# A change to a kernel

A Trainium2 kernel in Tile. Each change is traced through the code before it is run; then its result is given, and at the end why.

## The inputs

From the reference program:

~~~python
D_MODEL = 2048
BATCH = 1
SEQ = 256
DEPTH = 1
CTX_LEN = 256
GRID_W = 64
HG_HEADS = 8
HG_KEY_DIM = 128
HG_VAL_DIM = 128
HG_KEY_WIDTH = HG_HEADS * HG_KEY_DIM
HG_WIDTH = HG_HEADS * HG_VAL_DIM
CONV_CH = D_MODEL - HG_WIDTH
CONV_GROUPS = 8
CONV_WIDTH = 31
CHUNK = 64
D_FF = 5632
FFN_CONV = 3
N_MOD = 6
EPS = 1e-6
LN_EPS = 1e-5
IN_SIZES = (HG_KEY_WIDTH, HG_KEY_WIDTH, HG_KEY_WIDTH, HG_WIDTH, HG_WIDTH, CONV_CH, CONV_CH)
IN_COLS = sum(IN_SIZES)
kernel_name = "hgrn2_conformer_hybrid_dit"
_drawn_inputs = setup_inputs
def setup_inputs(seed: int = 0) -> dict:
    key = jax.random.key(seed)
    ks = jax.random.split(key, 20)
    nrm = lambda k, shape, s: jax.random.normal(k, shape, jnp.float32) * s
    D = D_MODEL
    return {
        "x": nrm(ks[0], (BATCH, SEQ, D), 1.0),
        "c": nrm(ks[1], (BATCH, D), 1.0),
        "ctx": nrm(ks[2], (BATCH, CTX_LEN, D), 1.0),
        "c_ctx": nrm(ks[3], (D,), 1.0),
        "w_mod": nrm(ks[4], (DEPTH, D, N_MOD * D), 0.5 * D ** -0.5),
        "b_mod": nrm(ks[5], (DEPTH, N_MOD * D), 0.02),
        "norm_w": 1.0 + nrm(ks[6], (DEPTH, 4, D), 0.02),
        "w_in": nrm(ks[7], (DEPTH, D, IN_COLS), D ** -0.5),
        "lb_logits": nrm(ks[8], (2, DEPTH, HG_KEY_WIDTH), 1.0),
        "hg_norm_w": 1.0 + nrm(ks[9], (DEPTH, HG_VAL_DIM), 0.02),
        "conv_w": nrm(ks[10], (DEPTH, CONV_WIDTH, CONV_CH), CONV_WIDTH ** -0.5),
        "conv_b": nrm(ks[11], (DEPTH, CONV_CH), 0.02),
        "conv_ln_w": 1.0 + nrm(ks[12], (DEPTH, CONV_CH), 0.02),
        "conv_ln_b": nrm(ks[13], (DEPTH, CONV_CH), 0.02),
        "w_out": nrm(ks[14], (DEPTH, D, D), D ** -0.5),
        "ffn_up": nrm(ks[15], (DEPTH, D, 2 * D_FF), D ** -0.5),
        "ffn_conv_w": nrm(ks[16], (DEPTH, FFN_CONV, FFN_CONV, D_FF), (FFN_CONV * FFN_CONV) ** -0.5),
        "ffn_conv_b": nrm(ks[17], (DEPTH, D_FF), 0.02),
        "ffn_down": nrm(ks[18], (DEPTH, D_FF, D), D_FF ** -0.5),
    }
def setup_inputs(seed=0):
    import zlib
    import numpy as np
    out = dict(_drawn_inputs(seed))
    spreads = {}
    factors = {'ctx': 8.0,
     'c_ctx': 8.0,
     'norm_w': 4.092,
     'hg_norm_w': 22.574,
     'conv_b': 35.286,
     'conv_ln_w': 64.0,
     'conv_ln_b': 64.0,
     'ffn_conv_b': 8.0}
    for name, (base, spread) in spreads.items():
        noise = np.random.default_rng([zlib.crc32(name.encode()), seed]).standard_normal(out[name].shape)
        drawn = base * np.exp(spread * noise) if base else spread * noise
        out[name] = __import__('jax').numpy.asarray(drawn.astype(out[name].dtype))
    for name, factor in factors.items():
        out[name] = (out[name] * factor).astype(out[name].dtype)
    return out
~~~

## The kernel

This version passes the check below. Parts that the changes do not touch are left out, as marked.

~~~python
import numpy as np
import concourse.bacc as bacc
import concourse.bass as bass
import concourse.tile as tile
from concourse import mybir
from concourse.bass_utils import run_bass_kernel_spmd
F32 = mybir.dt.float32
F32R = mybir.dt.float32r
U8 = mybir.dt.uint8
ALU = mybir.AluOpType
AF = mybir.ActivationFunctionType
PSUM = bass.MemoryType.PSUM
P = 128
D = 2048
SEQ = 256
DEPTH = 1
HEADS = 8
HW = 1024
CONVW = 31
DFF = 5632
NFF = DFF // P
KB = D // P
EPS = 1e-6
LN_EPS = 1e-5
TAP = 0.65
ET = mybir.EngineType
P0_ROW = 1
P0_PRIO = 300
P0_X, P0_C = 0, 0
P0_E = 1, 1, 2
GEMV_N = 1
GEMV_CAP = 3
ACT_M = 64
GEMV_H = {"ff": 2, "fb": 0, "q": 1, "b": 1, "a": 0}
GEMV_G = 0.2
GEMV_W = 0.7
WARM2 = 22
G_HEADS = 6
H2_J = 2
P0_ENG = {ET.PE, ET.SP}
Y_DG, Y_CR, Y_CX, Y_O, Y_OT, Y_CT = 18, 7, 6, 2.5, 7, 9
Y_GT, Y_NORM = {2: 14, 3: 14, 4: 5, 5: 5}, 4
WBUF = 2048 + 64
WIDE, NARROW = (0, 0), (16, 16)
LEVELS = (1, 2, 4, 8, 16, 32, 64)
_PCOLS = [
    ("cT", KB),
    ("ccT", KB),
    ("lb", 2 * DEPTH * HEADS),
    ("bmod", 6 * KB),
    ("nw", 4 * KB),
    ("cw", HEADS * CONVW),
    ("cb", HEADS),
    ("lnw", HEADS),
    ("lnb", HEADS),
    ("hgw", 1),
    ("fcw", NFF * 9),
    ("fcb", NFF),
]
_POFF = {}
_n = 0
for _name, _w in _PCOLS:
    _POFF[_name] = (_n, _n + _w)
    _n += _w
NPAR = _n
def _ap(t, off, dims):
    return bass.AP(t.tensor, t.offset + off, [list(t.ap[0])] + [list(d) for d in dims])
class _H2:
    def __init__(self, k, wo, x1):
        self.k, self.nc, self.wo, self.x1 = k, k.nc, wo, x1
        self.ps, self.ht = {}, {}
    def transpose(self, tb, q, dg, bank):
        ps = self.ps[tb, q] = bank("x2T")
        for j in range(4):
            kb = q * 4 + j
            self.nc.tensor.matmul(ps[:, j * P:(j + 1) * P], self.x1[:, tb, kb * P:(kb + 1) * P], dg, start=True,
                                  stop=True)
    def modulate(self, tb, q, act, js=range(4)):
        ps = self.ps[tb, q]
        if 0 in js:
            self.ht[tb, q] = self.wo.tile([P, 4, P], F32, tag="ht2", name="ht2", bufs=3)
        ht = self.ht[tb, q]
        for j in js:
            kb = q * 4 + j
            pv = ps[:, j * P:(j + 1) * P]
            sc, sh = self.k.mc[:, 2, kb:kb + 1], self.k.mc[:, 1, kb:kb + 1]
            if act:
                self.nc.scalar.activation(ht[:, j, :], pv, AF.Identity, scale=sc, bias=sh)
            else:
                self.nc.vector.tensor_scalar(ht[:, j, :], pv, sc, sh, op0=ALU.mult, op1=ALU.add)
    def part(self, i, tb, q):
        return self.k.h2[:, q * 4:(q + 1) * 4, i, tb * P:(tb + 1) * P]
    def hi(self, tb, q):
        self.nc.scalar.copy(self.part(0, tb, q), self.ht[tb, q])
    def lo(self, tb, q):
        self.nc.vector.tensor_sub(self.part(1, tb, q), self.ht.pop((tb, q)), self.part(0, tb, q).bitcast(F32))
class _Kernel:
    def __init__(self, tc, a):
        self.tc = tc
        self.nc = tc.nc
        self.a = a
        self.tasks = {}
        self.due = 0
        self.ms = None
    def raw_tile(self, src, prio=600):
        with self.tc.high_priority(prio):
            raw = self.stg.tile([P, 2048], F32, tag="raw", name="raw", bufs=3)
            self.nc.sync.dma_start(raw, src)
        return raw
    def wtile(self, i, prio=600, hi=None, lo=None):
        src, (oh, ol) = self.srcs[i], self.places[i]
        raw = self.raws.pop(0) if self.raws else self.raw_tile(src, prio)
        with self.tc.high_priority(prio):
            if hi is None:
                hi = self.stg.tile([P, WBUF], F32R, tag="whi", name="whi", bufs=3)[:, oh:oh + 2048]
            self.nc.scalar.copy(hi, raw)
            if lo is None:
                lo = self.stg.tile([P, WBUF], F32R, tag="wlo", name="wlo", bufs=3)[:, ol:ol + 2048]
            self.nc.vector.tensor_sub(lo, raw, hi.bitcast(F32))
        return hi, lo
    def start_stream(self, srcs, places):
        self.srcs = srcs
        self.places = places
        self.raws = []
        self.room = []
        self.pos = 0
        self.nxt = None
        self.prio = 600
    def take(self, ahead=True):
        cur = self.nxt if self.nxt is not None else self.wtile(self.pos)
        self.pos += 1
        self.nxt = None
        if ahead:
            self.stage()
        return cur
    def stage(self):
        room = self.room.pop(0) if self.room else (None, None)
        if self.pos < len(self.srcs):
            self.nxt = self.wtile(self.pos, self.prio, *room)
    def spawn(self, kind, gen):
        old = self.tasks.pop(kind, None)
        if old is not None:
            for _ in old[1]:
                pass
        self.tasks[kind] = [next(gen), gen]
    def tick(self, us):
        for kind in list(self.tasks):
            t = self.tasks[kind]
            t[0] -= us
            while t[0] <= 0:
                w = next(t[1], None)
                if w is None:
                    del self.tasks[kind]
                    break
                t[0] += w
    def finish(self, *kinds):
        for kind in kinds:
            if kind in self.tasks:
                for _ in self.tasks.pop(kind)[1]:
                    pass
    def mm3_w(self, out, hi, lo, xh, xl, kb, start, stop):
        nc = self.nc
        wh = hi[:, kb * P:(kb + 1) * P]
        wl = lo[:, kb * P:(kb + 1) * P]
        nc.tensor.matmul(out, wh, xh, start=start, stop=False)
        nc.tensor.matmul(out, wh, xl, start=False, stop=False)
        nc.tensor.matmul(out, wl, xh, start=False, stop=stop)
    def mm3_x(self, out, hi, lo, xh, xl, kb, start, stop, w=512, tick=True):
        nc = self.nc
        wh = hi[:, kb * w:(kb + 1) * w]
        wl = lo[:, kb * w:(kb + 1) * w]
        nc.tensor.matmul(out, xh, wh, start=start, stop=False)
        nc.tensor.matmul(out, xh, wl, start=False, stop=False)
        nc.tensor.matmul(out, xl, wh, start=False, stop=stop)
        if tick:
            self.tick(w * 3 / 2400)
    def keep_warm(self, n, out, w, x):
        for _ in range(n):
            self.nc.tensor.matmul(out, w, x, start=True, stop=True)
    def mm_tile(self, name="mm"):
        return self.pmm.tile([P, 512], F32, tag="mm", name=name)
    def ax_tile(self, name="ax"):
        return self.pax.tile([P, 512], F32, tag="ax", name=name)
    def par(self, name, i=0, n=1):
        o = _POFF[name][0]
        return self.params[:, o + i:o + i + n]
    def rsqrt(self, out, t):
        self.nc.gpsimd.tensor_tensor(out, t, self.mhalf[:, :out.shape[-1]], op=ALU.pow)
    def order(self, engines=None):
        if self.ms is not None:
            self.ms.__exit__(None, None, None)
        self.ms = None
        if engines:
            self.ms = self.tc.manual_schedule(engines=engines)
            self.ms.__enter__()
    def run(self):
        tc, nc, a = self.tc, self.nc, self.a
        def enter(**kw):
            p = tc.tile_pool(**kw)
            return p, p.__enter__()
        def leave(p):
            p.__exit__(None, None, None)
# ... lines 203 to 208 left out
        self.gemv_list = [(s, kb) for s in (2, 3, 4) for kb in range(KB)]
        win = lambda i, h: a["win"][i, h]
        srcs = []
        for h in range(HEADS):
# ... lines 213 to 221 left out
        self.x0 = self.gp.tile([P, 4, 512], F32, tag="x0", name="x0")
        self.big0 = self.gp.tile([P, 4, 512], F32, name="big0")
        self.big = self.gp.tile([P, 2, 4, 512], F32, tag="big", name="big")
        flat = lambda i: (self.big[:, i - 1] if i else self.big0).rearrange("p b c -> p (b c)")
        self.oT = flat(1).rearrange("p (h t) -> p h t", h=HEADS)
        self.yc = flat(2).rearrange("p (h t) -> p h t", h=HEADS)
        self.new_gacc = lambda: flat(0)
        hTp, self.hTp = enter(name="hTp", bufs=1, side="right")
        self.hT = self.hTp.tile([P, KB, 2, 512], F32R, name="hT")
# ... lines 231 to 253 left out
        self.y_hi = yt.tile([P, KB, SEQ], F32R, name="y_hi")
        y_lo = yt.tile([P, KB - HEADS, SEQ], F32R, name="y_lo")
        y_lo2 = self.gp.tile([P, HEADS, SEQ], F32R, tag="x0", name="y_lo2")
        self.y_lo = [(y_lo2[:, kb, :] if kb < HEADS else y_lo[:, kb - HEADS, :]) for kb in range(KB)]
        for kb in list(range(HEADS, KB)) + list(range(G_HEADS)):
# ... lines 259 to 265 left out
        h2p, h2 = enter(name="h2p", bufs=1, side="right")
        self.h2 = h2.tile([P, KB, 2, SEQ], F32R, name="h2")
        wop, wo = enter(name="wo", bufs=1)
        self.phase2(wo)
        leave(wop)
        leave(ytp)
# ... lines 272 to 274 left out
        self.hid_hi = hid.tile([P, NFF, SEQ], F32R, name="hid_hi")
        self.hid_lo = hid.tile([P, NFF, SEQ], F32R, name="hid_lo")
# ... lines 277 to 289 left out
    def consts(self):
        nc, a, cst = self.nc, self.a, self.cst
        self.params = cst.tile([P, NPAR], F32, name="params")
        nc.sync.dma_start(self.params, a["params"])
        self.ident = cst.tile([P, P], F32, name="ident")
        self.masks = cst.tile([P, 5, 32], U8, name="masks")
        self.onecol = cst.tile([P, 1], F32, name="onecol")
        nc.gpsimd.memset(self.onecol, 1.0)
        self.mhalf = cst.tile([P, 2], F32, name="mhalf")
# ... lines 299 to 301 left out
        mx = cst.tile([P, n], F32, name="lbmx")
# ... lines 303 to 305 left out
        ex = cst.tile([P, DEPTH, n], F32, name="lbex")
# ... lines 307 to 309 left out
        sm = cst.tile([P, n], F32, name="lbsm")
# ... lines 311 to 317 left out
        cum = cst.tile([P, n], F32, name="lbcum")
# ... lines 319 to 321 left out
        self.lb = cst.tile([P, n], F32, name="lbv")
        nc.vector.tensor_sub(self.lb, cum, ex[:, 0, :])
        self.oml = cst.tile([P, n], F32, name="oml")
        nc.vector.tensor_scalar(self.oml, self.lb, -1.0, 1.0, op0=ALU.mult, op1=ALU.add)
        o = _POFF["cT"][0]
        cc = self.params[:, o:o + 2 * KB]
        self.cs = cst.tile([P, 2 * KB], F32, name="cs")
        nc.scalar.activation(self.cs, cc, AF.Sigmoid)
        nc.vector.tensor_mul(self.cs, cc, self.cs)
        self.bsc1 = cst.tile([P, KB], F32, name="bsc1")
        nc.vector.tensor_scalar_add(self.bsc1, self.par("bmod", KB, KB), 1.0)
        self.ab = cst.tile([P, 2, KB, 2], F32, name="ab")
        self.mc = cst.tile([P, 4, KB], F32, name="mc")
    def late_consts(self):
        self.nc.sync.dma_start(self.ident, self.a["ident"])
    def load_masks(self, p0):
        nc, a = self.nc, self.a
        nm = 5 * 32
        mk = p0.tile([P, nm], F32, tag="mk", name="mk")
        nc.sync.dma_start(mk, a["masks"])
        nc.vector.tensor_copy(self.masks.rearrange("p l s -> p (l s)"), mk)
    def phase0(self, p0, px, srcs):
        nc, a = self.nc, self.a
        x0, big = self.x0, self.big
        rstd = p0.tile([P, 4], F32, name="rstd0")
        def load_x(b):
            src = a["x"] if b < 2 else a["ctx"]
            rows = src[0, (b % 2) * P:(b % 2 + 1) * P, :]
            nc.sync.dma_start(x0[:, b, :], rows[:, 0:512])
            nc.sync.dma_start(self.big0[:, b, :], rows[:, 512:1024])
            nc.sync.dma_start(big[:, :, b, :], rows[:, 1024:].rearrange("p (n c) -> p n c", n=2))
        sums = {}
        def square_x(b, i):
            if i == 0:
                sums[b] = self.sm.tile([P, 5], F32, tag="ss5", name="ss5", bufs=4)
            ss = sums[b][:, i:i + 1]
            src = (x0[:, b, :], self.big0[:, b, :], big[:, :, b, :])[i]
            if i == 0 and b:
                junk = p0.tile([P, 512], mybir.dt.bfloat16, tag="mkv", name="junkv")
                nc.vector.scalar_tensor_tensor(junk, src, 1.0 / D, src, op0=ALU.mult, op1=ALU.mult, accum_out=ss)
            else:
                junk = p0.tile([P, 2, 512], mybir.dt.bfloat16, tag="mk", name="junk")
                nc.scalar.activation(junk if i == 2 else junk[:, 0, :], src, AF.Square, scale=D ** -0.5, accum_out=ss)
        def factor_x(b):
            ss = sums[b]
            nc.vector.tensor_scalar(ss[:, 3:4], ss[:, 0:1], ss[:, 1:2], EPS, op0=ALU.add, op1=ALU.add)
            nc.vector.tensor_add(ss[:, 4:5], ss[:, 3:4], ss[:, 2:3])
            self.rsqrt(rstd[:, b:b + 1], ss[:, 4:5])
        def scale_x(b, i):
            x = (x0[:, b, :], self.big0[:, b, :], big[:, :, b, :])[i]
            nc.vector.tensor_scalar_mul(x, x, rstd[:, b:b + 1])
        self.nt = 0
        vps = [self.mm_tile("v") for _ in range(4)]
        vw = self.vx.tile([P, 2, 2, 1024], F32R, tag="vx", name="vw")
        rows = {}
        vt = p0.tile([P, 4, 256], F32, name="vt")
        cz = p0.tile([P, KB, 32], F32, name="cz")
# ... lines 379 to 381 left out
        def gemv_row(q, t):
            if t == 0:
                rows[q] = px.tile([P, 512], F32, tag="row", name="row", bufs=P0_ROW)
            tag, n = (("raw", 3), ("whi", 3), ("wlo", 3))[self.nt % 3]
            self.nt += 1
            w = self.stg.tile([P, 2048 if tag == "raw" else WBUF], F32, tag=tag, name="mraw", bufs=n)[:, 0:2048]
# ... lines 388 to 391 left out
            if t == 3:
                r = p0.tile([P, 512], F32, tag="rows", name="rows")
# ... lines 394 to 396 left out
        def columns(q):
# ... lines 398 to 400 left out
            cv = self.sm.tile([P, 2, 2, 2], F32, tag="cv", name="cv", bufs=2)
            nc.vector.reduce_sum(cv, col.rearrange("p (s j g c) -> p s j c g", s=2, j=2, g=4)[:, :, :, 0:2, :],
                                 axis=mybir.AxisListType.X)
            A = self.ab[:, 1, q * 2:(q + 1) * 2, :]
            B = self.ab[:, 0, q * 2:(q + 1) * 2, :]
# ... lines 406 to 412 left out
        def transpose_x(q):
            for kb in (2 * q, 2 * q + 1):
                tps[kb] = self.ax_tile("xT")
                n, o = divmod(kb * P, 512)
                for b in range(4):
                    src = (x0, self.big0, big[:, 0], big[:, 1])[n][:, b, o:o + P]
                    nc.tensor.transpose(tps[kb][:, b * P:(b + 1) * P], src, self.ident)
        def make_h(q):
            for kb in (2 * q, 2 * q + 1):
                tp = tps.pop(kb)
                ht = p0.tile([P, 512], F32, tag="ht", name="ht", bufs=2)
                for i in range(2):
                    sl = slice(i * 256, (i + 1) * 256)
                    nc.scalar.activation(ht[:, sl], tp[:, sl], AF.Identity, scale=self.ab[:, 1, kb, i:i + 1],
                                         bias=self.ab[:, 0, kb, i:i + 1])
                self.split(self.hT_hi[:, kb, :], self.hT_lo[:, kb, :], ht)
        def v_raw(n, q):
            raw = p0.tile([P, 1024], F32, tag="vraw", name="vraw", bufs=2)
            nc.sync.dma_start(raw, a["wv"][n, q // 2][:, (q % 2) * 1024:(q % 2 + 1) * 1024])
            return raw
        def v_load(n, q):
            self.split(vw[:, n, 0, :], vw[:, n, 1, :], v_raw(n, q))
        def v_part(n, q, ps, b, start, stop):
            for k2 in range(2):
                kb = 2 * q + k2
                self.mm3_x(ps, vw[:, n, 0, :], vw[:, n, 1, :], self.hT_hi[:, kb, b * P:(b + 1) * P],
                           self.hT_lo[:, kb, b * P:(b + 1) * P], k2, start and k2 == 0, stop and k2 == 1)
        def v0(q, b):
            v_part(0, q, vps[b], b, q == 0, q == 7)
        def v1(q, b):
            ps = self.ax_tile("v1")
            v_part(1, q, ps, b, True, True)
            if q:
                v1_add(q, b, ps)
            return ps
        def v1_add(q, b, ps):
            acc = x0[:, b, :]
            if q > 1:
                nc.vector.tensor_add(acc, ps, acc)
                return
            for old, new, sl in ((acc[:, 0:256], acc[:, 0:256], slice(0, 256)),
                                 (vt[:, b, :], vt[:, b, :] if q == 0 else acc[:, 256:512], slice(256, 512))):
                if q == 0:
                    nc.vector.tensor_copy(new, ps[:, sl])
                else:
                    nc.vector.tensor_add(new, ps[:, sl], old)
        def first_x(b):
            tp = self.ax_tile("xT")
            for kb in range(2):
                nc.tensor.transpose(tp[:, kb * P:(kb + 1) * P], x0[:, b, kb * P:(kb + 1) * P], self.ident)
            return tp
        def first_m(b, tp):
            ht = p0.tile([P, 2, P], F32, tag="ht", name="ht", bufs=2)
            for kb in range(2):
                nc.scalar.activation(ht[:, kb, :], tp[:, kb * P:(kb + 1) * P], AF.Identity,
                                     scale=self.ab[:, 1, kb, b // 2:b // 2 + 1], bias=self.ab[:, 0, kb, b // 2:b // 2 + 1])
            return ht
        def first_s(b, ht):
            self.split(self.hT_hi[:, 0:2, b * P:(b + 1) * P], self.hT_lo[:, 0:2, b * P:(b + 1) * P], ht)
        load_x(0)
# ... lines 473 to 496 left out
        def ready_x(b):
            factor_x(b)
            scale_x(b, 0)
        def squares_x(b):
            for i in range(3):
                square_x(b, i)
        ps = v1(0, 0)
# ... lines 504 to 507 left out
        ht = first_m(1, tp)
# ... lines 509 to 513 left out
        ps = v1(0, 1)
        ht = first_m(2, tp)
# ... lines 516 to 521 left out
        ps = v1(0, 2)
# ... lines 523 to 525 left out
        ps = v1(0, 3)
# ... lines 527 to 540 left out
        def step(q, b):
            with self.tc.high_priority(P0_PRIO):
                if b == P0_X:
                    transpose_x(q - 1)
                if b == P0_C:
                    columns(q - 1)
                    make_h(q - 1)
# ... lines 548 to 584 left out
        self.v = self.vx.tile([P, 4, HW], F32, tag="vx", name="v")
# ... lines 586 to 589 left out
    def gemv(self, n):
        self.due = min(self.due + n, len(self.gemv_list))
        for _ in range(min(GEMV_CAP, max(1, round(n)))):
            if self.due < 1 or "cols" in self.tasks:
                break
            self.due -= 1
            self.gemv_tile(*self.gemv_list.pop(0))
    def gemv_tile(self, s, kb):
        nc = self.nc
        w = self.stg.tile([P, 2048], F32, tag="raw", name="graw", bufs=3)
# ... lines 600 to 631 left out
    def gate_rows(self, G, s):
        nc = self.nc
        for q in range(4):
            ps = self.ax_tile("gbc")
            for j in range(4):
                kb = q * 4 + j
                nc.tensor.transpose(ps[:, j * P:(j + 1) * P], self.mc[:, s - 2, kb:kb + 1].to_broadcast([P, P]),
                                    self.ident)
            nc.scalar.copy(G[:, q * 512:(q + 1) * 512], ps)
    def gemm_w(self, key, x, n, late=False):
        hi, lo = self.take()
        ps = self.mm_tile(key)
        wk = lambda w, kb: w[:, kb * P:(kb + 1) * P]
        if late:
            for q in range(KB // 4):
                for i, (w, part) in enumerate(((hi, 0), (lo, 0), (hi, 1))):
                    for kb in range(4 * q, 4 * q + 4):
                        self.nc.tensor.matmul(ps[:, :n], wk(w, kb), x[:, kb, part], start=kb == 0 and i == 0,
                                              stop=kb == KB - 1 and i == 2)
            return ps
        for kb in range(KB):
            self.mm3_w(ps[:, :n], hi, lo, x[:, kb, 0, :n], x[:, kb, 1, :n], kb, kb == 0, kb == KB - 1)
            self.tick(n * 3 / 2400)
        return ps
    def head_gemm(self, h):
        st = {}
        for key, n in (("ff", 512), ("fb", 512), ("q", SEQ)):
            st[key] = self.gemm_w(key, self.hT, n)
            self.gemv(GEMV_H[key] + (1 if h == 0 else 0))
        self.spawn("head", self.head(h, st))
    def head(self, h, st):
        nc, hp = self.nc, self.hp
        FF = self.x0[:, 0:2, :]
        att = self.x0[:, 2:4, :].rearrange("p a (b t) -> p (a b) t", t=SEQ)
        KQ = hp.tile([P, 6, SEQ], F32, tag="KQ", name="KQ")
        K, Q, KC = (KQ[:, 4], KQ[:, 1]), (KQ[:, 3], KQ[:, 2]), (KQ[:, 5], KQ[:, 0])
        for d, key in ((1, "ff"), (0, "fb")):
            i = (0 if d == 1 else 1) * HEADS + h
            nc.scalar.activation(FF[:, d, :], st[key], AF.Sigmoid)
            nc.scalar.activation(FF[:, d, :], FF[:, d, :], AF.Identity, scale=self.oml[:, i:i + 1],
                                 bias=self.lb[:, i:i + 1])
            nc.scalar.activation(_ap(KQ, 4 * SEQ if d else SEQ, [[SEQ if d else -SEQ, 2], [1, SEQ]]),
                                 FF[:, d, :].rearrange("p (a t) -> p a t", a=2), AF.Identity, scale=-1.0,
                                 bias=self.onecol)
        qs = hp.tile([P, SEQ], F32, tag="qs", name="qs")
        nc.scalar.activation(qs, st["q"][:, :SEQ], AF.Sigmoid)
        nc.vector.tensor_mul(qs, st["q"][:, :SEQ], qs)
        ks = hp.tile([P, SEQ], F32, tag="ks", name="ks")
        nc.vector.tensor_add(ks, K[0], K[1])
        nc.vector.tensor_mul(_ap(KQ, 3 * SEQ, [[-SEQ, 2], [1, SEQ]]), FF[:, :, 0:SEQ],
                             qs.unsqueeze(1).to_broadcast([P, 2, SEQ]))
        F = FF.rearrange("p a t -> p (a t)")
        toff, tds, tnext = 0, 512, 0
        kq = [(ks, qs)]
        for m in LEVELS:
            nb = SEQ // m
            if m < 32:
                km = hp.tile([P, SEQ], F32, tag="km", name="km", bufs=5)
                qm = hp.tile([P, SEQ], F32, tag="qm", name="qm", bufs=5)
# ... lines 691 to 705 left out
            else:
                t = lambda d, i: F[:, toff + d * tds + i:toff + d * tds + i + 1]
                for i, o in enumerate(range(0, SEQ, 2 * m)):
                    e0, e1 = slice(o, o + m), slice(o + m, o + 2 * m)
                    for x, e, f in ((Q[0], e0, t(0, 2 * i + 1)), (Q[1], e1, t(1, 2 * i)),
                                    (K[0], e0, t(1, 2 * i + 1)), (K[1], e1, t(0, 2 * i))):
                        nc.scalar.activation(x[:, e], x[:, e], AF.Copy, scale=f)
            nc.vector.tensor_mul(_ap(F, tnext, [[nb // 2, 2], [1, nb // 2]]),
                                 _ap(F, toff, [[tds, 2], [2, nb // 2]]),
                                 _ap(F, toff + 1, [[tds, 2], [2, nb // 2]]))
            toff, tds, tnext = tnext, nb // 2, (512 if m == 1 else tnext + nb)
        te = hp.tile([P, 2], F32, tag="te", name="te")
        nc.vector.tensor_copy(te, _ap(F, toff + 1, [[tds - 1, 2]]))
        n = SEQ - 1
        for d, o, i in ((1, 512 + 512 - 1, -1), (0, SEQ, 1)):
            e = _ap(FF, o, [[i, n]])
            nc.vector.tensor_tensor_scan(e, e, e, 1.0, op0=ALU.mult, op1=ALU.bypass)
        for kc, e in ((KC[0][:, 0:n], FF[:, 1, SEQ + 1:2 * SEQ]), (KC[1][:, 1:SEQ], FF[:, 0, SEQ:SEQ + n])):
            nc.vector.tensor_mul(kc, kc, e)
        yield Y_DG
        def keys(ps, col, k, w, q):
            for b in range(2):
                for j in range(4):
                    i = 4 * b + j
                    nc.tensor.matmul(ps[32 * j:32 * (j + 1), col + b * w:col + (b + 1) * w], k(32 * i), q(32 * i),
                                     start=True, stop=True)
        def level(ps, col, li):
            k, q = kq[li]
            keys(ps, col, lambda o: k[:, o:o + 32], 32,
                 lambda o: q[:, (o ^ 32 if li == 6 else o):(o ^ 32 if li == 6 else o) + 32])
        def part(ps, col):
            return ps[:, col:col + 64].rearrange("p (b t) -> p b t", b=2)
        def choose(li, src):
            nc.vector.copy_predicated(diag, self.masks[:, li, :].unsqueeze(1).to_broadcast([P, 2, 32]), src)
# ... lines 740 to 742 left out
        diag = hp.tile([P, 2, 32], F32, tag="diag", name="diag")
        nc.scalar.copy(diag, part(psd, 0))
        for li in range(4):
            choose(li, part(psd, 64 * (li + 1)))
        yield Y_CR
        psc = self.ax_tile("cr")
        for li in (5, 6):
            level(psc, 384 + 64 * (li - 5), li)
        k, q = kq[7]
        keys(psc, 256, lambda o: k[:, o:o + 32], 64, lambda o: q[:, (o & 128) | (~o & 64):((o & 128) | (~o & 64)) + 64])
        keys(psc, 0, lambda o: K[o // P][:, o:o + 32], P, lambda o: Q[1][:, P:SEQ] if o < P else Q[0][:, 0:P])
        choose(4, part(psc, 384))
        for j in range(4):
            r = slice(32 * j, 32 * (j + 1))
            nc.scalar.copy(_ap(att[r], 32 * (j ^ 1), [[SEQ + P, 2], [1, 32]]), part(psc, 448)[r])
        for p, c in ((0, 64), (64, 0)):
            nc.scalar.copy(_ap(att[p:p + 64], c, [[SEQ + P, 2], [1, 64]]),
                           psc[p:p + 64, 256:384].rearrange("p (b t) -> p b t", b=2))
        nc.scalar.copy(_ap(att, P, [[P, 2], [1, P]]), psc[:, 0:SEQ].rearrange("p (b t) -> p b t", b=2))
        for j in range(4):
            r = slice(32 * j, 32 * (j + 1))
            nc.scalar.copy(_ap(att[r], 32 * j, [[SEQ + P, 2], [1, 32]]), diag[r])
        nc.scalar.activation(Q[0][:, 0:P], Q[0][:, 0:P], AF.Copy, scale=te[:, 0:1])
        nc.scalar.activation(Q[1][:, P:SEQ], Q[1][:, P:SEQ], AF.Copy, scale=te[:, 1:2])
        yield Y_CX
        ps = self.ax_tile("cx")
        for sb in range(2):
# ... lines 770 to 772 left out
        nc.scalar.copy(att[:, 2:4, :], ps.rearrange("p (b t) -> p b t", b=2))
        yield Y_O
        ps = self.ax_tile("o")
        for tb in range(2):
# ... lines 777 to 780 left out
    def readout(self, h, ps):
        nc, hp = self.nc, self.hp
        on = hp.tile([P, SEQ], F32, tag="on", name="on")
        ss = self.sm.tile([P, 2], F32, tag="ss", name="ss", bufs=4)
        rs = self.sm.tile([P, 2], F32, tag="rr", name="rr", bufs=4)
        for tb in range(2):
            nc.scalar.activation(on[:, tb * P:(tb + 1) * P], ps[:, tb * P:(tb + 1) * P], AF.Square,
                                 scale=P ** -0.5, accum_out=ss[:, tb:tb + 1])
        nc.vector.tensor_scalar_add(ss, ss, EPS)
        self.rsqrt(rs, ss)
        for tb in range(2):
            nc.scalar.activation(on[:, tb * P:(tb + 1) * P], ps[:, tb * P:(tb + 1) * P], AF.Copy,
                                 scale=rs[:, tb:tb + 1])
        yield Y_OT
        pt = self.ax_tile("oT")
        for tb in range(2):
            nc.tensor.transpose(pt[:, tb * P:(tb + 1) * P], on[:, tb * P:(tb + 1) * P], self.ident)
        nc.scalar.activation(self.oT[:, h, :], pt[:, 0:SEQ], AF.Copy, scale=self.par("hgw"))
    def conv_gemm(self, j):
        st = {}
        for key in ("b", "a"):
            st[key] = self.gemm_w(key, self.hT, SEQ)
            self.gemv(GEMV_H[key])
        self.spawn("conv", self.conv(j, st))
    def conv(self, j, st):
        nc, hp = self.nc, self.hp
        u = hp.tile([P, SEQ], F32, tag="u", name="u", bufs=2)
        nc.scalar.activation(u, st["b"][:, :SEQ], AF.Sigmoid)
        nc.vector.tensor_mul(u, st["a"][:, :SEQ], u)
        acc = [hp.tile([P, SEQ], F32, tag="acc", name="acc", bufs=2) for _ in range(2)]
        c0 = CONVW // 2
        nc.scalar.activation(acc[0], u, AF.Identity, scale=self.par("cw", j * CONVW + c0), bias=self.par("cb", j))
        nc.gpsimd.memset(acc[1], 0.0)
        for i, k in enumerate([k for k in range(CONVW) if k != c0]):
            o = k - c0
            lo, hi = max(0, -o), min(SEQ, SEQ - o)
            d = acc[i & 1][:, lo:hi]
            nc.vector.scalar_tensor_tensor(d, u[:, lo + o:hi + o], self.par("cw", j * CONVW + k), d,
                                           op0=ALU.mult, op1=ALU.add)
            yield TAP
        nc.vector.tensor_add(acc[0], acc[0], acc[1])
        acc = acc[0]
        self.spawn("norm", self.conv_norm(j, acc))
    def conv_norm(self, j, acc):
        nc, hp = self.nc, self.hp
        yield Y_NORM
        ps = self.ax_tile("ct")
        un = hp.tile([P, SEQ], F32, tag="un", name="un", bufs=1)
        st6 = self.sm.tile([P, 2, 6], F32, tag="st6", name="st6", bufs=2)
        mv = self.sm.tile([P, 2, 2], F32, tag="mv", name="mv", bufs=2)
        for tb in range(2):
            sl = slice(tb * P, (tb + 1) * P)
            nc.tensor.transpose(ps[:, sl], acc[:, sl], self.ident)
        for tb in range(2):
            sl = slice(tb * P, (tb + 1) * P)
            nc.vector.bn_stats(st6[:, tb, :], ps[:, sl])
            nc.vector.bn_aggr(mv[:, tb, :], st6[:, tb, :])
        rs = self.sm.tile([P, 2], F32, tag="rr", name="rr", bufs=4)
        nm = self.sm.tile([P, 2], F32, tag="nm", name="nm", bufs=2)
        nc.vector.tensor_scalar_add(mv[:, :, 1], mv[:, :, 1], LN_EPS)
        self.rsqrt(rs, mv[:, :, 1])
        for tb in range(2):
            sl = slice(tb * P, (tb + 1) * P)
            nc.vector.scalar_tensor_tensor(nm[:, tb:tb + 1], mv[:, tb, 0:1], -1.0, rs[:, tb:tb + 1],
                                           op0=ALU.mult, op1=ALU.mult)
            nc.scalar.activation(un[:, sl], ps[:, sl], AF.Identity, scale=rs[:, tb:tb + 1], bias=nm[:, tb:tb + 1])
        yield Y_CT
        pt = self.ax_tile("cT")
        for tb in range(2):
            sl = slice(tb * P, (tb + 1) * P)
            nc.tensor.transpose(pt[:, sl], un[:, sl], self.ident)
        w, b = self.par("lnw", j), self.par("lnb", j)
        if j == HEADS - 1:
            nc.scalar.activation(self.yc[:, j, :], pt[:, 0:SEQ], AF.Silu, scale=w, bias=b)
        else:
            z = hp.tile([P, SEQ], F32, tag="un", name="z", bufs=1)
            nc.scalar.activation(z, pt[:, 0:SEQ], AF.Identity, scale=w, bias=b)
            nc.scalar.activation(self.yc[:, j, :], z, AF.Sigmoid)
            nc.vector.tensor_mul(self.yc[:, j, :], z, self.yc[:, j, :])
    def split(self, hi, lo, src):
        self.nc.scalar.copy(hi, src)
        self.nc.vector.tensor_sub(lo, src, hi.bitcast(F32))
    def g_gemm(self, h):
        nc = self.nc
        ps = self.gemm_w("g", self.hT, SEQ)
        sg = self.hp.tile([P, SEQ], F32, tag="km", name="sg", bufs=5) if h < G_HEADS else self.yc[:, h, :]
        nc.scalar.activation(sg, ps[:, :SEQ], AF.Silu)
        nc.vector.tensor_mul(self.oT[:, h, :], sg, self.oT[:, h, :])
    def phase2(self, wo):
        nc, a = self.nc, self.a
        x1 = self.vx.tile([P, 2, D], F32, tag="vx", name="x1")
        for tb in range(2):
            nc.sync.dma_start(x1[:, tb, :], a["x"][0, tb * P:(tb + 1) * P, :])
        Y = wo.tile([P, 2, D], F32, name="Y")
        G = wo.tile([P, D], F32, name="G")
        ss = wo.tile([P, 2, 4], F32, name="ss2")
        junk = wo.tile([P, 512], mybir.dt.bfloat16, name="junk2", bufs=1)
        self.gate_rows(G, 2)
        def mm(ps, n, i, kq, ops, tb):
            for k4 in range(4):
                kb = kq * 4 + k4
                self.mm3_x(ps, *ops, self.y_hi[:, kb, tb * P:(tb + 1) * P], self.y_lo[kb][:, tb * P:(tb + 1) * P],
                           k4, i == 0 and k4 == 0, i == 3 and k4 == 3)
        def post(ps, n, tb):
            sl = slice(n * 512, (n + 1) * 512)
            nc.scalar.activation(junk, ps, AF.Square, scale=D ** -0.5, accum_out=ss[:, tb, n:n + 1])
            nc.vector.tensor_mul(Y[:, tb, sl], ps, G[:, sl])
        order = (2, 3, 0, 1)
        for n in range(3):
            ps = [self.mm_tile("wo") for _ in range(2)]
            for i, kq in enumerate(order):
                if n == 2 and i == 3:
                    self.room = [tuple(self.h2[:, k:k + 4].rearrange("p k i t -> p (k i t)") for k in (h, h + 4))
                                 for h in (0, 8)]
                    wroom = self.gp.tile([P, 2, 2048], F32R, tag="big", name="wroom")
                    self.room += [(None, None), (wroom[:, 0], wroom[:, 1])]
                ops = self.take()
                for tb in range(2):
                    mm(ps[tb], n, i, kq, ops, tb)
                self.gemv(GEMV_W)
            for tb in range(2):
                post(ps[tb], n, tb)
        part = wo.tile([P, 2], F32, name="part2")
        nc.vector.reduce_sum(part, ss[:, :, 0:3], axis=mybir.AxisListType.X)
        nc.vector.tensor_scalar_add(part, part, EPS)
        self.x1d = self.tc.dram_tile([2, P, D], F32, name="x1d")
        ps = [self.mm_tile("wo") for _ in range(2)]
        ops = []
        for i, kq in enumerate(order):
            ops.append(self.take())
            mm(ps[0], 3, i, kq, ops[i], 0)
            if i == 0:
                while self.gemv_list:
                    self.finish("cols")
                    self.gemv(1)
        self.order({ET.PE, ET.Activation, ET.DVE})
        self.raws += [self.raw_tile(self.srcs[self.pos + i]) for i in (1, 2)]
        h2 = _H2(self, wo, x1)
        chain = self.residual(wo, x1, Y, G, ps[0], ss, part, junk, 0)
        next(chain)
        next(chain)
        next(chain)
        self.finish("cols")
        for i in range(3):
            mm(ps[1], 3, i, order[i], ops[i], 1)
        dg = next(chain)
        h2.transpose(0, 0, dg, self.ax_tile)
        h2.transpose(0, 1, dg, self.ax_tile)
        mm(ps[1], 3, 3, order[3], ops[3], 1)
        h2.transpose(0, 2, dg, self.ax_tile)
        h2.transpose(0, 3, dg, self.ax_tile)
        h2.modulate(0, 0, 0)
        h2.modulate(0, 1, 1)
        h2.hi(0, 1)
        h2.hi(0, 0)
        chain = self.residual(wo, x1, Y, G, ps[1], ss, part, junk, 1)
        next(chain)
        h2.modulate(0, 2, 1)
        next(chain)
        h2.hi(0, 2)
        next(chain)
        h2.lo(0, 0)
        h2.modulate(0, 3, 1)
        h2.hi(0, 3)
        self.keep_warm(WARM2, self.mm_tile("warm"), self.y_hi[:, 0, 0:P], ops[3][0][:, 0:512])
        dg = next(chain)
        h2.lo(0, 1)
        h2.lo(0, 2)
        for q in range(4):
            h2.transpose(1, q, dg, self.mm_tile)
        h2.modulate(1, 0, 0)
        h2.modulate(1, 1, 1, range(0, H2_J))
        h2.hi(1, 0)
        h2.modulate(1, 1, 1, range(H2_J, 4))
        h2.lo(0, 3)
        h2.lo(1, 0)
        h2.hi(1, 1)
        h2.modulate(1, 2, 0)
        h2.lo(1, 1)
        h2.modulate(1, 3, 1)
        h2.hi(1, 2)
        h2.lo(1, 2)
        h2.hi(1, 3)
        h2.lo(1, 3)
        self.order({ET.PE})
    def residual(self, wo, x1, Y, G, ps, ss, part, junk, tb):
        nc = self.nc
        tile1 = lambda name, n=1, bufs=4: wo.tile([P, n], F32, tag=name, name=name, bufs=bufs)
        nc.scalar.activation(junk, ps, AF.Square, scale=D ** -0.5, accum_out=ss[:, tb, 3:4])
        st, rs = tile1("st2"), tile1("rs2")
        nc.vector.tensor_add(st, ss[:, tb, 3:4], part[:, tb:tb + 1])
        self.rsqrt(rs, st)
        nc.vector.tensor_mul(Y[:, tb, 1536:2048], ps, G[:, 1536:2048])
        yield
        s3 = tile1("s3", 4, 2)
        for n in range(4):
            sl = slice(n * 512, (n + 1) * 512)
            nc.vector.scalar_tensor_tensor(x1[:, tb, sl], Y[:, tb, sl], rs, x1[:, tb, sl], op0=ALU.mult, op1=ALU.add)
            nc.scalar.activation(junk, x1[:, tb, sl], AF.Square, scale=D ** -0.5, accum_out=s3[:, n:n + 1])
        nc.sync.dma_start(self.x1d[tb], x1[:, tb, :])
        yield
        st, rs, t = tile1("st2"), tile1("rs2"), tile1("st3", 2)
        nc.vector.tensor_scalar(t[:, 0:1], s3[:, 0:1], s3[:, 1:2], s3[:, 2:3], op0=ALU.add, op1=ALU.add)
        nc.vector.tensor_scalar(st, s3[:, 3:4], t[:, 0:1], EPS, op0=ALU.add, op1=ALU.add)
        self.rsqrt(rs, st)
        yield
        dg = wo.tile([P, P], F32, tag="dg2", name="dg2", bufs=2)
        nc.vector.tensor_scalar_mul(dg, self.ident, rs)
        yield dg
    def phase3(self, up):
        nc = self.nc
        for j in range(NFF):
            ps = self.gemm_w("gate", self.h2, SEQ, j == 0)
            ge = self.gate_conv(up, j, ps)
            if j == 0:
                self.settle()
            self.prio = 600 if j else 0
            ps = self.gemm_w("val", self.h2, SEQ)
            self.prio = 600
            hd = up.tile([P, SEQ], F32, tag="hd", name="hd")
            nc.vector.tensor_mul(hd, ps[:, :SEQ], ge)
            self.split(self.hid_hi[:, j, :], self.hid_lo[:, j, :], hd)
    def settle(self):
        ps = self.ax_tile("warm")
        for i in range(4):
            self.nc.tensor.transpose(ps[:, i * P:(i + 1) * P], self.ident, self.ident)
        self.keep_warm(3, ps, self.h2[:, 0, 0, 0:P], self.h2[:, 0].rearrange("p i t -> p (i t)"))
    def gate_conv(self, up, j, ps):
        nc = self.nc
        g = up.tile([P, 4, 64], F32, tag="gate", name="gate")
        acc = up.tile([P, 4, 64], F32, tag="gacc3", name="gacc3")
        psv = ps[:, :SEQ].rearrange("p (r c) -> p r c", r=4)
        nc.scalar.copy(g, psv)
        nc.scalar.activation(acc, psv, AF.Identity, scale=self.par("fcw", j * 9 + 4), bias=self.par("fcb", j))
        taps = [(dy, dx) for dy in (-1, 0, 1) for dx in (-1, 0, 1) if dy or dx]
        for dy, dx in taps:
            r0, r1 = max(0, -dy), min(4, 4 - dy)
            c0, c1 = max(0, -dx), min(64, 64 - dx)
            o = acc[:, r0:r1, c0:c1]
            nc.vector.scalar_tensor_tensor(o, g[:, r0 + dy:r1 + dy, c0 + dx:c1 + dx],
                                           self.par("fcw", j * 9 + (dy + 1) * 3 + dx + 1), o,
                                           op0=ALU.mult, op1=ALU.add)
        ge = up.tile([P, SEQ], F32, tag="ge", name="ge")
        nc.scalar.activation(ge, acc.rearrange("p r c -> p (r c)"), AF.Gelu)
        return ge
    def phase4(self, dn):
        nc, a = self.nc, self.a
        x1 = dn.tile([P, 2, D], F32, name="x1r")
        Y = dn.tile([P, 2, D], F32, name="Y4")
        ss = dn.tile([P, 2, 4], F32, name="ss4")
        self.new_gacc = lambda: dn.tile([P, D], F32, tag="gacc", name="gacc4")
        self.gemv_list = [(5, kb) for kb in range(KB)]
        NQ = NFF // 4
        G, late = None, []
        def mm(kq, ops, tb):
            for k4 in range(4):
                kb = kq * 4 + k4
                self.mm3_x(ps[tb], *ops, self.hid_hi[:, kb, tb * P:(tb + 1) * P],
                           self.hid_lo[:, kb, tb * P:(tb + 1) * P], k4, kb == 0, kb == NFF - 1)
        for n in range(4):
            ps = [self.mm_tile("dn") for _ in range(2)]
            for kq in range(NQ):
                if n == 3 and kq == NQ - 2:
# ... lines 1044 to 1052 left out
                if not self.gemv_list and not self.tasks and G is None:
                    G = dn.tile([P, D], F32, tag="gacc", name="G4")
                    self.gate_rows(G, 5)
                    for tb in range(2):
                        nc.sync.dma_start(x1[:, tb, :], self.x1d[tb])
                        for w in late:
                            nc.vector.tensor_mul(Y[:, tb, w], Y[:, tb, w], G[:, w])
            if n == 3:
                rs = dn.tile([P, 2], F32, name="rs4")
                st = dn.tile([P, 2], F32, name="st4")
                part = dn.tile([P, 2], F32, name="part4")
                nc.vector.reduce_sum(part, ss[:, :, 0:3], axis=mybir.AxisListType.X)
                nc.vector.tensor_scalar_add(part, part, EPS)
            sl = slice(n * 512, (n + 1) * 512)
            for tb in range(2):
                junk = dn.tile([P, 512], F32, tag="junk", name="junk4")
                nc.scalar.activation(junk, ps[tb], AF.Square, scale=D ** -0.5, accum_out=ss[:, tb, n:n + 1])
                if n == 3:
                    nc.vector.tensor_add(st[:, tb:tb + 1], part[:, tb:tb + 1], ss[:, tb, 3:4])
                    self.rsqrt(rs[:, tb:tb + 1], st[:, tb:tb + 1])
                if G is None:
                    nc.vector.tensor_copy(Y[:, tb, sl], ps[tb])
# ... lines 1075 to 1078 left out
        for tb in range(2):
            for n in range(4):
                sl = slice(n * 512, (n + 1) * 512)
                nc.vector.scalar_tensor_tensor(Y[:, tb, sl], Y[:, tb, sl], rs[:, tb:tb + 1], x1[:, tb, sl],
                                               op0=ALU.mult, op1=ALU.add)
                nc.sync.dma_start(a["out"][0, tb * P:(tb + 1) * P, sl], Y[:, tb, sl])
def _col_tiles(w):
    c = w.shape[1] // P
    return np.ascontiguousarray(w.reshape(KB, P, c, P).transpose(2, 1, 0, 3)).reshape(c, P, KB * P)
def _row_tiles(w):
    k, c = w.shape
    t = w.reshape(k // 512, 4, P, c // 512, 512).transpose(3, 0, 2, 1, 4)
    return np.ascontiguousarray(t).reshape(c // 512, k // 512, P, 2048)
def _cols(v):
    v = v.reshape(v.shape[:-1] + (v.shape[-1] // P, P))
    return np.moveaxis(v, -1, 0).reshape(P, -1)
def _pack(inputs):
    w_mod, w_in = inputs["w_mod"][0], inputs["w_in"][0]
# ... lines 1097 to 1101 left out
    a["wm2"] = np.stack([np.ascontiguousarray(w_mod[:, s * D:(s + 1) * D]).reshape(KB, P, D) for s in range(2, 6)])
    sl = lambda i: w_in[:, i * HW:(i + 1) * HW]
    a["wv"] = _row_tiles(sl(3))
    a["win"] = np.stack([_col_tiles(sl(i)) for i in (1, 2, 0, 4, 5, 6)])
# ... lines 1106 to 1122 left out
    }
    a["params"] = np.ascontiguousarray(np.concatenate([parts[n] for n, _ in _PCOLS], axis=1))
    i = np.arange(P)
    a["ident"] = np.eye(P, dtype=np.float32)
    a["masks"] = np.ascontiguousarray(np.stack(
        [((i[:, None] % 32 // (2 * m) == i[None, :32] // (2 * m)) & (i[:, None] % 32 // m != i[None, :32] // m))
         .astype(np.float32) for m in LEVELS[:5]], axis=1)).reshape(P, -1)
    return a
def kernel(**inputs):
    nc = bacc.Bacc("TRN2", target_bir_lowering=False, num_devices=1, dynamic_dma_scratch_size=1024)
    inputs = {k: np.asarray(v) for k, v in inputs.items()}
    arrays = {f"in_{k}_dram": v for k, v in _pack(inputs).items()}
    aps = {k[3:-5]: nc.dram_tensor(k, v.shape, mybir.dt.from_np(v.dtype), kind="ExternalInput").ap()
           for k, v in arrays.items()}
    aps["out"] = nc.dram_tensor("out_0_dram", (1, SEQ, D), F32, kind="ExternalOutput").ap()
    with tile.TileContext(nc) as tc:
        _Kernel(tc, aps).run()
    r = run_bass_kernel_spmd(nc, [arrays], core_ids=[0])
    return r.results[0]["out_0_dram"]
~~~

## The check

Each version is built for the chip and then run in the instruction-level simulator with its race detector on. The run must end, and the outputs must be finite and agree with the reference within bounds. A version can fail by a data race, a semaphore race, a deadlock, NaN or inf, wrong values, a read of memory that it has not written, or a refusal by the build. The simulator fills memory that was never written with NaN and refuses most reads of bytes that still belong to an earlier tile. Tile gives a tile its slot at its first write; tiles of one tag take their slots in the order in which the code first writes them, while other ready work may be reordered; a deadlock over slots is found when the kernel is built.

## Change 1, to the kernel above

~~~diff
--- before.py
+++ after.py
@@ -34,7 +34,7 @@
 GEMV_H = {"ff": 2, "fb": 0, "q": 1, "b": 1, "a": 0}
 GEMV_G = 0.2
 GEMV_W = 0.7
-WARM2 = 22
+WARM2 = 7
 G_HEADS = 6
 H2_J = 2
 P0_ENG = {ET.PE, ET.SP}
@@ -78,7 +78,7 @@
     def modulate(self, tb, q, act, js=range(4)):
         ps = self.ps[tb, q]
         if 0 in js:
-            self.ht[tb, q] = self.wo.tile([P, 4, P], F32, tag="ht2", name="ht2", bufs=3)
+            self.ht[tb, q] = self.wo.tile([P, 4, P], F32, tag="ht2", name="ht2", bufs=7)
         ht = self.ht[tb, q]
         for j in js:
             kb = q * 4 + j
@@ -900,6 +900,19 @@
                 self.gemv(GEMV_W)
             for tb in range(2):
                 post(ps[tb], n, tb)
+        xy = wo.tile([P, 3, 4], F32, name="xy")
+        for n in range(4):
+            nc.scalar.activation(junk, x1[:, 1, n * 512:(n + 1) * 512], AF.Square, scale=D ** -0.5,
+                                 accum_out=xy[:, 0, n:n + 1])
+        for n in range(3):
+            sl = slice(n * 512, (n + 1) * 512)
+            nc.vector.scalar_tensor_tensor(self.junkv(wo), Y[:, 1, sl], 2.0 / D, x1[:, 1, sl], op0=ALU.mult,
+                                           op1=ALU.mult, accum_out=xy[:, 1, n:n + 1])
+            nc.scalar.activation(junk, Y[:, 1, sl], AF.Square, scale=D ** -0.5, accum_out=xy[:, 2, n:n + 1])
+        xyp = wo.tile([P, 3], F32, name="xyp")
+        nc.vector.reduce_sum(xyp[:, 0:1], xy[:, 0, :], axis=mybir.AxisListType.X)
+        nc.vector.tensor_scalar_add(xyp[:, 0:1], xyp[:, 0:1], EPS)
+        nc.vector.reduce_sum(xyp[:, 1:3], xy[:, 1:3, 0:3], axis=mybir.AxisListType.X)
         part = wo.tile([P, 2], F32, name="part2")
         nc.vector.reduce_sum(part, ss[:, :, 0:3], axis=mybir.AxisListType.X)
         nc.vector.tensor_scalar_add(part, part, EPS)
@@ -933,34 +946,37 @@
         h2.modulate(0, 1, 1)
         h2.hi(0, 1)
         h2.hi(0, 0)
-        chain = self.residual(wo, x1, Y, G, ps[1], ss, part, junk, 1)
+        chain = self.residual2(wo, x1, Y, G, ps[1], ss, part, junk, 1, xy, xyp)
         next(chain)
         h2.modulate(0, 2, 1)
-        next(chain)
         h2.hi(0, 2)
-        next(chain)
-        h2.lo(0, 0)
-        h2.modulate(0, 3, 1)
-        h2.hi(0, 3)
         self.keep_warm(WARM2, self.mm_tile("warm"), self.y_hi[:, 0, 0:P], ops[3][0][:, 0:512])
         dg = next(chain)
+        h2.transpose(1, 0, dg, self.mm_tile)
+        h2.modulate(0, 3, 1, range(0, H2_J))
+        next(chain)
+        h2.transpose(1, 1, dg, self.mm_tile)
+        h2.modulate(1, 0, 0)
+        h2.hi(1, 0)
+        h2.modulate(1, 1, 1)
+        h2.hi(1, 1)
+        h2.modulate(0, 3, 1, range(H2_J, 4))
+        next(chain)
+        h2.transpose(1, 2, dg, self.mm_tile)
+        h2.lo(0, 0)
+        next(chain)
+        h2.transpose(1, 3, dg, self.mm_tile)
+        h2.lo(1, 0)
+        h2.modulate(1, 2, 0)
+        h2.hi(1, 2)
+        h2.hi(0, 3)
         h2.lo(0, 1)
-        h2.lo(0, 2)
-        for q in range(4):
-            h2.transpose(1, q, dg, self.mm_tile)
-        h2.modulate(1, 0, 0)
-        h2.modulate(1, 1, 1, range(0, H2_J))
-        h2.hi(1, 0)
-        h2.modulate(1, 1, 1, range(H2_J, 4))
-        h2.lo(0, 3)
-        h2.lo(1, 0)
-        h2.hi(1, 1)
-        h2.modulate(1, 2, 0)
         h2.lo(1, 1)
         h2.modulate(1, 3, 1)
-        h2.hi(1, 2)
+        h2.hi(1, 3)
+        h2.lo(0, 2)
         h2.lo(1, 2)
-        h2.hi(1, 3)
+        h2.lo(0, 3)
         h2.lo(1, 3)
         self.order({ET.PE})
     def residual(self, wo, x1, Y, G, ps, ss, part, junk, tb):
@@ -987,6 +1003,42 @@
         dg = wo.tile([P, P], F32, tag="dg2", name="dg2", bufs=2)
         nc.vector.tensor_scalar_mul(dg, self.ident, rs)
         yield dg
+    def junkv(self, wo):
+        return wo.tile([P, 512], mybir.dt.bfloat16, tag="junkv2", name="junkv2")
+    def residual2(self, wo, x1, Y, G, ps, ss, part, junk, tb, xy, xyp):
+        nc = self.nc
+        tile1 = lambda name, n=1, bufs=4: wo.tile([P, n], F32, tag=name, name=name, bufs=bufs)
+        sls = [slice(n * 512, (n + 1) * 512) for n in range(4)]
+        nc.scalar.activation(junk, ps, AF.Square, scale=D ** -0.5, accum_out=ss[:, tb, 3:4])
+        st, rs = tile1("st2"), tile1("rs2")
+        nc.vector.tensor_mul(Y[:, tb, sls[3]], ps, G[:, sls[3]])
+        nc.vector.tensor_add(st, ss[:, tb, 3:4], part[:, tb:tb + 1])
+        self.rsqrt(rs, st)
+        nc.scalar.activation(junk, Y[:, tb, sls[3]], AF.Square, scale=D ** -0.5, accum_out=xy[:, 2, 3:4])
+        nc.vector.scalar_tensor_tensor(self.junkv(wo), Y[:, tb, sls[3]], 2.0 / D, x1[:, tb, sls[3]], op0=ALU.mult,
+                                       op1=ALU.mult, accum_out=xy[:, 1, 3:4])
+        t = tile1("st3", 2)
+        nc.vector.tensor_add(t[:, 0:1], xy[:, 1, 3:4], xyp[:, 1:2])
+        nc.vector.tensor_scalar(t[:, 1:2], xy[:, 2, 3:4], xyp[:, 2:3], rs, op0=ALU.add, op1=ALU.mult)
+        st, rs2 = tile1("st2"), tile1("rs2")
+        nc.vector.tensor_scalar(st, t[:, 1:2], t[:, 0:1], rs, op0=ALU.add, op1=ALU.mult)
+        nc.vector.tensor_scalar(st, st, xyp[:, 0:1], EPS, op0=ALU.add, op1=ALU.max)
+        self.rsqrt(rs2, st)
+        def add(n):
+            nc.vector.scalar_tensor_tensor(x1[:, tb, sls[n]], Y[:, tb, sls[n]], rs, x1[:, tb, sls[n]], op0=ALU.mult,
+                                           op1=ALU.add)
+        yield
+        add(0)
+        dg = wo.tile([P, P], F32, tag="dg2", name="dg2", bufs=2)
+        nc.vector.tensor_scalar_mul(dg, self.ident, rs2)
+        yield dg
+        add(1)
+        yield
+        add(2)
+        yield
+        add(3)
+        nc.sync.dma_start(self.x1d[tb], x1[:, tb, :])
+        yield
     def phase3(self, up):
         nc = self.nc
         for j in range(NFF):
~~~

### Trace

1. The diff, in order.
 - `WARM2` goes 22 -> 7: fewer PE warm matmuls into one `mm` bank.
 - Tag `ht2` goes from `bufs=3` to `bufs=7`; its shape stays [128, 4, 128] fp32.
 - After the n loop: new tiles `xy` [P,3,4] and `xyp` [P,3] in `wo`; ACT squares of x1 and Y for tb=1; DVE products of Y and x1 into tag `junkv2`; three reductions.
 - The tb=1 tail uses `residual2`, with modulate, hi, lo and transposes reordered.
 - New `junkv` (bf16 [P,512], pool default bufs) and generator `residual2`.

2. Arithmetic of `residual2`. The old code summed squares of x1 + rs*Y over D. The new one expands this to xx + rs*(2xy + rs*yy). `xy[:, 0, n]` holds squares of x1 with scale D**-0.5, which gives xx/D. `xy[:, 1, n]` carries 2.0 / D. `xy[:, 2, n]` holds yy/D. `t[:, 1:2]` = (yy3 + yy012)*rs. Then `st` = (t1 + t0)*rs, then st + xx + EPS, floored at EPS. The last floor guards the `pow` against a negative base. The expansion is right.

3. Are all slots of `xy` written before they are read? `reduce_sum(xyp[:, 0:1], xy[:, 0, :])` reads four columns, and `range(4)` wrote four. `xy[:, 1:3, 0:3]` reads columns 0 to 2 of rows 1 and 2, written by `range(3)`. Column 3 of rows 1 and 2 is written in `residual2` before `xy[:, 1, 3:4]` and `xy[:, 2, 3:4]` are read. `xyp` columns 0, 1 and 2 are all written. Y[:, 1, 0:1536] comes from `post` for n = 0, 1, 2. x1[:, 1, :] comes from the DMA at the top of `phase2`. No unwritten read here.

4. Does x1 get changed before its old value is squared? The pre-sums and the product for slice 3 are traced before `add(0)`, and Tile tracks the write after read. Row tb=0 is updated by `residual` in separate columns. The sums see the old x1.

5. Transposes against the adds. `h2.transpose(1, 0, ...)` reads x1 columns 0 to 511, after `add(0)`. The next `next(chain)` runs `add(1)`, before transpose 1; the next runs `add(2)`; the next runs `add(3)` and the DMA, before transpose 3. `dg` comes from the second `next`, after `rs2`. Each transpose has its slice updated first.

6. Manual order on PE, ACT and DVE: can it lock over `ht2`? First writes go (0,0), (0,1), (0,2), (0,3), (1,0), (1,1), (1,2), (1,3). With seven slots only (1,3) must wait. Its first write is traced after `h2.lo(0, 0)`, `lo(1, 0)`, `lo(0, 1)` and `lo(1, 1)`, so (0,0) is already free in the DVE order. With the old three slots (0,3) would need `lo(0, 0)`, which now comes later; the growth removes that wait. No cycle over this tag.

7. `st2` and `rs2` have four slots: two each for tb=0, two each for tb=1, four first writes in all. `st3` has two uses and `dg2` two. `junkv2` is only a sink, reused on one engine. No cycle over these.

8. hi, lo and modulate coverage. For (0,3), `range(0, H2_J)` creates the tile and `range(H2_J, 4)` finishes it before `hi(0, 3)`. The tb=1 quarters each have modulate, hi and lo once, in that order. `lo` for (0,0) to (0,3) appears once each. All of `h2` is written.

9. PSUM. The transposes for tb=1 take `mm` tiles after `warm`; `ps[1]` is last read by the first part of `residual2`, ahead of the modulates on their engines. How many banks `pmm` holds is in the left-out part of `run`. With four, say, the order wo, wo, warm, (1,0) is followed by (1,1) on the first wo bank, whose reads are past.

10. Operands. The new DVE ops read PSUM once at most (`ps` times G); the rest sit in SBUF. `rsqrt` on GpSimd reads and writes SBUF only. Pointer scalars are fp32 columns. Legal.

11. Space, as `ht2` grows by 4*2048 = 8192 B and `junkv2` by 1024 B. Bytes per partition live in `phase2`:
 - gp: x0 8192 (`y_lo2` shares it), big0 8192, big 16384 (`wroom` shares it): 32768.
 - vx: x1 16384.
 - stg: raw 3*8192 = 24576; whi 3*2112*4 = 25344; wlo 25344: 75264.
 - yt: y_hi 16384, y_lo 8192: 24576.
 - h2: 16*2*256*4 = 32768.
 - wo: Y 16384, G 8192, junk2 1024, ht2 7*2048 = 14336, dg2 2*512 = 1024, junkv2 1024: 41984.
 Running sum: 32768 + 16384 + 75264 + 24576 + 32768 + 41984 = 223744.

12. The constants. `NPAR` = 16+16+16+96+64+248+8+8+8+1+396+44 = 921 columns, 3684 B. ident 512, masks 160, cs 128, ab 256, mc 256, bsc1 64, six lb tiles of 64 = 384, onecol and mhalf 12. Together 5456, sum 229200. Small `sm` tags: ss5 80, cv 64, ss 32, rr 32, st6 96, mv 32, nm 16 = 352, sum 229552. Small `wo` tiles: ss2 32, part2 8, st2 16, rs2 16, s3 32, st3 16, xy 48, xyp 12 = 180, sum 229732, before any padding.

13. Is that above the limit? The Trainium skill's SBUF page gives 224 KiB active per partition on trn2, 229376 B, with descriptor scratch taken from it. The kernel asks for `dynamic_dma_scratch_size=1024`; if that comes off per partition, 228352 remain. The demand passes 229376 by 356 B with no scratch and no padding, and by about 1.4 KiB with scratch. Rounding small tiles up only adds to it.

14. Does the sum agree with the passing version? Removing 8192 + 1024 + 60 leaves about 220456, under either limit, so no constant contradicts it. Could a pool counted be closed already? `leave(wop)` and `leave(ytp)` come after `phase2`; `h2` is read in `phase3`; gp, vx and stg are used inside `phase2`. All counted bytes are held together. The pool openings and their bufs are left out, but one buffer each is the least, so the sum is a lower bound.

15. Weighing. Dataflow, slot order and arithmetic close. The space total does not: `ht2` at seven slots plus `junkv2` pushes phase 2 past the partition. That is met at allocation, before any simulation. The forecast is a refusal by the build for lack of space; the margin is small, so some doubt stays over how the builder counts.

Verdict before the run: the build refuses it (chance of passing: 14 in 100).

### Result

The version was refused by the build.

~~~text
ValueError: Not enough space for pool "wo" with 41.59375 kb per partition, max_allocated=0 in MemoryType.SB. There was 39.25 kb per partition left
  Pool allocated at kernel.py:200
  line 1191, in kernel: _Kernel(tc, aps).run()
  line 289, in run: leave(cpool)
  line 202, in leave: p.__exit__(None, None, None)
~~~

## Trying a fix

Steps 11 to 15 found it: pool "wo" wants 41.59375 kb against 39.25 kb left. A repair must free 2.34375 kb. One of seven `ht2` slots gives 2 kb; sending the DVE products to `junk` instead of `junkv2` gives 1 kb more.

~~~diff
--- before.py
+++ after.py
@@ -79,5 +79,5 @@
         ps = self.ps[tb, q]
         if 0 in js:
-            self.ht[tb, q] = self.wo.tile([P, 4, P], F32, tag="ht2", name="ht2", bufs=7)
+            self.ht[tb, q] = self.wo.tile([P, 4, P], F32, tag="ht2", name="ht2", bufs=6)
         ht = self.ht[tb, q]
         for j in js:
@@ -907,5 +907,5 @@
         for n in range(3):
             sl = slice(n * 512, (n + 1) * 512)
-            nc.vector.scalar_tensor_tensor(self.junkv(wo), Y[:, 1, sl], 2.0 / D, x1[:, 1, sl], op0=ALU.mult,
+            nc.vector.scalar_tensor_tensor(junk, Y[:, 1, sl], 2.0 / D, x1[:, 1, sl], op0=ALU.mult,
                                            op1=ALU.mult, accum_out=xy[:, 1, n:n + 1])
             nc.scalar.activation(junk, Y[:, 1, sl], AF.Square, scale=D ** -0.5, accum_out=xy[:, 2, n:n + 1])
@@ -1004,6 +1004,4 @@
         nc.vector.tensor_scalar_mul(dg, self.ident, rs)
         yield dg
-    def junkv(self, wo):
-        return wo.tile([P, 512], mybir.dt.bfloat16, tag="junkv2", name="junkv2")
     def residual2(self, wo, x1, Y, G, ps, ss, part, junk, tb, xy, xyp):
         nc = self.nc
@@ -1016,5 +1014,5 @@
         self.rsqrt(rs, st)
         nc.scalar.activation(junk, Y[:, tb, sls[3]], AF.Square, scale=D ** -0.5, accum_out=xy[:, 2, 3:4])
-        nc.vector.scalar_tensor_tensor(self.junkv(wo), Y[:, tb, sls[3]], 2.0 / D, x1[:, tb, sls[3]], op0=ALU.mult,
+        nc.vector.scalar_tensor_tensor(junk, Y[:, tb, sls[3]], 2.0 / D, x1[:, tb, sls[3]], op0=ALU.mult,
                                        op1=ALU.mult, accum_out=xy[:, 1, 3:4])
         t = tile1("st3", 2)
~~~

The pool falls to 38.59375 kb, under the 39.25 kb left. With six slots, (1,2) is the first `ht2` tile to wait, and `h2.lo(0, 0)` is traced before it; (1,3) follows four subtractions. Sharing `junk` adds write-after-write waits between ACT and DVE, all forward in traced order, so no cycle arises. The remaining risk is an untested later fault in the reordered tail, such as bank supply in `pmm`, whose size is not printed. Chance of passing: 88 in 100.

The patched version passed the check.

The pass confirms that `wo` now fits and that neither six `ht2` slots nor the shared `junk` locks the order (the patched version was not run on a chip). It cures the fault for the check. It gives up one slot and the separate DVE sink, so ACT and DVE writes to `junk` wait on each other. The forecast's doubt over `pmm` concerned left-out lines.

## Why change 1 failed

The rule, borne out by the build's message, is that a pool must fit whole in what the pools still open leave free of the partition. Every slot counts, live or not, and small buffers are rounded up, to 32 B by the match with the reported size. Before the change `wo` held three `ht2` slots and no `junkv2`, `xy` or `xyp`: 33280 B, inside the room by 6912 B.

On a chip. The build refuses this version, so no program exists and nothing reaches a chip.

The trace in hindsight. The cause is the one forecast. Steps 11 to 13 decided it, by adding up phase 2 in bytes.

Step 12 is false in "st3 16": `tile1("st3", 2)` takes the default `bufs=4`, so it is 4 x 8 = 32 B, and the small `wo` tiles come to 196 B unpadded, not 180. The unpadded total then becomes 229748 B, which is 372 B over 229376; the finding stands.

The result settles the doubt over the margin: the room is 2400 B short. Step 13's saying that rounding "only adds to it" holds, since `wo` alone rounds from 42180 B to 42592 B.

Step 9 rested on a guess at the banks of `pmm`, and step 14 on pool openings that are mostly unseen; those of `hTp`, `h2p` and `wo` are printed, each with `bufs=1`. Step 1's "three reductions" are two added `reduce_sum` calls, which give three sums, and one add of EPS.

To carry over. When a change raises `bufs` on a tag, enlarges a tile or adds tiles to a pool that opens while other pools are held, add up the whole partition in bytes. Take each tag's `bufs` from its call, helper default or pool default, and round small buffers up.
